# A change to a kernel

A Trainium2 kernel in raw Bass. Each change is traced through the code before it is run; then its result is given, and at the end why.

## The inputs

From the reference program:

~~~python
D_MODEL = 1024
BATCH = 1
SEQ = 256
DEPTH = 2
EPS = 1e-6
GRID_W = 64
D_MIX = D_MODEL
HEAD_DIM = 64
ATT_HEADS = (D_MIX // 2) // HEAD_DIM
ATT_KV_HEADS = 2
ATT_GROUP = ATT_HEADS // ATT_KV_HEADS
ATT_WIDTH = ATT_HEADS * HEAD_DIM
KV_WIDTH = ATT_KV_HEADS * HEAD_DIM
ATT_SCALE = HEAD_DIM ** -0.5
Q_BLOCK = 128
ROPE_THETA = 10000.0
ROPE_AXIS_DIM = HEAD_DIM // 2
HGRN_WIDTH = D_MIX // 4
HGRN_DK = 64
HGRN_DV = 64
HGRN_HEADS = HGRN_WIDTH // HGRN_DV
HGRN_CHUNK = 16
CONV_WIDTH = D_MIX - ATT_WIDTH - HGRN_WIDTH
CONV_KERNEL = 31
CONV_PAD = (CONV_KERNEL - 1) // 2
D_FF = 4 * D_MODEL
IN_COLS = ATT_WIDTH + 2 * KV_WIDTH + 5 * HGRN_WIDTH + 2 * CONV_WIDTH
N_A_LAYERS = DEPTH // 2
N_B_LAYERS = DEPTH - N_A_LAYERS
DN_ALPHA = (2.0 * DEPTH) ** 0.25
DN_BETA = (8.0 * DEPTH) ** -0.25
LN_EPS = 1e-5
HEAD_NORM_EPS = 1e-6
MIX_WIDTH = D_MODEL
MEM_LEN = 256
MEM_HEADS = 4
MEM_HEAD_DIM = D_MODEL // 16
MEM_WIDTH = MEM_HEADS * MEM_HEAD_DIM
GLA_HEADS = 4
GLA_GATE_RANK = 16
def setup_inputs(seed=0):
    out = dict(first_inputs(seed))
    for name, value in second_inputs(seed + 1).items():
        if name != "x":
            out[name + "_2"] = value
    return out
def setup_inputs(seed=0):
    import zlib
    import numpy as np
    out = dict(_drawn_inputs(seed))
    spreads = {}
    factors = {'q_norm': 5.952,
     'k_norm': 6.797,
     'conv_ln_b': 4.442,
     'a_b_gate_2': 8.0,
     'a_norm_g_2': 21.918}
    for name, (base, spread) in spreads.items():
        noise = np.random.default_rng([zlib.crc32(name.encode()), seed]).standard_normal(out[name].shape)
        drawn = base * np.exp(spread * noise) if base else spread * noise
        out[name] = jnp.asarray(drawn.astype(out[name].dtype))
    for name, factor in factors.items():
        out[name] = (out[name] * factor).astype(out[name].dtype)
    return out
~~~

## The kernel

This version passes the check below. Parts that the changes do not touch are left out, as marked.

~~~python
from contextlib import ExitStack
import numpy as np
import concourse.bass as bass
from concourse import mybir
F32 = mybir.dt.float32
BF16 = mybir.dt.bfloat16
F32R = mybir.dt.float32r
I32 = mybir.dt.int32
U32 = mybir.dt.uint32
ALU = mybir.AluOpType
# ... lines 11 to 16 stand in the diff
KT = D // P
DEPTH = 2
HP = 2048
SLOTS = 4
HEAD = 64
EPS = 1e-6
LN_EPS = 1e-5
HEADS = 4
LEVELS = 7
STEPS = LEVELS + 2
DIAGS = 12
TAPS_AT = [4, 4, 5, 4, 4, 4, 3, 3]
CONV_K = 31
CONV_PAD = 15
D_FF = 4096
GLA_H, GLA_K, GLA_V, GLA_C = 4, 96, 192, 64
MEM_H = 4
SLOT_H = 6
GROUPS = 3
DN_ALPHA = (2.0 * DEPTH) ** 0.25
NEG = -1.0e30
KEYS = 128
PH = 8
TOPK = 16
FULL, NARROW = 4, 4
CANDS = FULL * TOPK + (TOPK - FULL) * NARROW
PAIRS = KEYS // 2
AHEAD = 32
UNIT = 4
UNITS = TOK // UNIT
TABLE_AT = 12
TABLE_END = 24
GROUPS_IN = 2 * KT * (TABLE_END - TABLE_AT)
HOT = 2
STORE = 32
STORES = TOK // STORE
UPS = STORE // UNIT
GB = 8
GSTEPS = GB // 2
GLOADS = KEYS // GB
POOL_LO = 6
N_MEM = 2 * DEPTH
N_IN, N_OUT, N_UP, N_DOWN = 10, 4, 16, 16
N_FIRST = [N_IN + N_OUT + 1 + N_UP + N_DOWN + (1 if l == 0 else 0) for l in range(DEPTH)]
N_MIX2, N_WQ, N_DENSE, N_SHARED = [11, 10], 8, 2 * PAIRS, 6
N_OUT2 = [N_OUT + 1, N_OUT]
N_SECOND = [N_MIX2[l] + N_OUT2[l] + N_WQ + N_DENSE for l in range(DEPTH)]
HP_FIRST = [0, N_FIRST[0]]
HP_SHARED = sum(N_FIRST) + N_SECOND[0]
HP_SECOND = [sum(N_FIRST), HP_SHARED + N_SHARED]
HP_DENSE = [HP_SECOND[l] + N_MIX2[l] + N_OUT2[l] + N_WQ for l in range(DEPTH)]
HP_MEM = [HP_FIRST[0] + N_IN + N_OUT, HP_FIRST[1] - 1, HP_FIRST[1] + N_IN + N_OUT, HP_SECOND[0] + N_MIX2[0] + N_OUT]
N_HP = HP_SECOND[1] + N_SECOND[1]
def u_at(s):
    return s if s < AHEAD else 2 * s - AHEAD + 1
def units_at(s, q0, q1):
    g = 2 * KT * (s - TABLE_AT)
    return range(UNITS * (g + q0) // GROUPS_IN, UNITS * (g + q1) // GROUPS_IN) if TABLE_AT <= s < TABLE_END else range(0)
def v_at(s):
    return AHEAD + 2 * s if s < PAIRS - AHEAD else PAIRS + s
CONST = {}
_c = 0
for _n, _w in (("ident", 128), ("iota", 128), ("zero", 128), ("blk", 128), ("ones", 128), ("rot", 128),
               ("cos", 256), ("sin", 256), ("gscan", 64)):
    CONST[_n] = (_c, _c + _w)
    _c += _w
N_CONST = _c
PAR = {}
_c = 0
for _n, _w in (("norm_mix", 8), ("norm_mlp", 8), ("qg", 1), ("kg", 1), ("ng", 2), ("cw", 62), ("cb", 2),
               ("lng", 2), ("lnb", 2)):
    PAR[_n] = (_c, _c + _w)
    _c += _w
N_PAR = _c
class Steps:
    def __init__(self, eng, own):
        self.eng, self.own, self.count = eng, own, {}
    def mark(self, ins, s=None, n=1):
        s = self.own if s is None else s
        self.count[s.name] = self.count.get(s.name, 0) + n
        ins.then_inc(s, n)
        return self.count[s.name]
    def step(self, ins, s=None):
        s = self.own if s is None else s
        self.eng.wait_ge(s, self.mark(ins, s))
def build(nc, stream, x_in, mem_in, const_in, par_in, lb_in, par2_in, wg2_in, mask_in, lev_in, rows_in, sk_in, out):
    ctx = ExitStack()
    with ctx:
        sems = {}
        def sem(name):
            if name not in sems:
                sems[name] = ctx.enter_context(nc.semaphore(name))
            return sems[name]
        cursor = [(nc.sbuf_base + 63) // 64 * 64]
        end = nc.sbuf_usable_end // 64 * 64
        def at(name, shape, dt=F32, off=None):
            size = int(np.prod(shape[1:])) * (2 if dt == BF16 else 4)
            o = cursor[0] if off is None else off
            if off is None:
                cursor[0] += (size + 63) // 64 * 64
            assert o + size <= end, (name, o + size, end)
# ... lines 118 to 126 stand in the diff
        X = at("x", [P, TT, D])
        mix0 = cursor[0]
        LBS = at("lbs", [P, 16], off=end - 64)
        PR = at("pr", [P, DEPTH, N_PAR], off=end - 64 - 704)
        LB = at("lb", [P, DEPTH, 2, 2, 2], off=end - 64 - 704 - 64)
        top = end - 64 - 704 - 64
        E = at("e", [P, 2, 2 * TOK])
        F = at("f", [P, 2, 2 * TOK])
        MIXF = at("mixf", [P, KT, TOK], off=mix0)
        KS = at("ks", [P, 2, 2 * TOK])
        QS = at("qs", [P, 2, 2 * TOK])
        Q = at("q", [P, 2 * TOK])
        VR = at("vr", [P, TT, 256])
        GT = at("gt", [P, 2 * TOK])
        AC = at("ac", [P, 2 * TOK])
        EG = at("eg", [P, 2 * TOK])
        UP = at("up", [P, 2, TOK + 2 * CONV_PAD])
        W = at("w", [P, 2 * TOK])
        XX = at("xx", [P, 2, 2 * TOK])
        TB = at("tb", [P, 2 * TOK])
        ACC = at("acc", [P, 2 * TOK])
        SCN = at("scn", [P, 2 * TOK])
        TOT = [at("tot0", [P, 2, TOK]), at("tot1", [P, 2, TOK // 2])]
        SS = at("ss", [P, 2, 2, 512])
        DG = at("dg", [P, DIAGS, P])
        QK = at("qk", [P, 5, TOK])
        VA = at("va", [P, TT, P])
        r1 = cursor[0]
        QK2 = at("qk2", [P, 5, TOK])
        QK3 = at("qk3", [P, 5, TOK])
        LEV = at("lev", [P, LEVELS, 2, 64], off=top - 4 * LEVELS * 128)
        assert cursor[0] <= top - 4 * LEVELS * 128, (cursor[0], top)
        XS = at("xs", [P, TT, D], off=r1)
# ... lines 160 to 174 stand in the diff
        def par(l, name, i=0, n=1):
            c = PAR[name][0] + i
            return PR[:, l, c:c + n]
        def flat(t):
            return t.rearrange("p a b -> p (a b)")
        def halves(t, m):
            return t.rearrange("p (b s m) -> p b s m", s=2, m=m)
        cursor[0] = mix0
        ROWS = at("rows", [P, 2, D])
        MIX2 = at("mix2", [P, KT, TOK])
        KVL = at("kvl", [P, 1024])
        QM = at("qm", [P, 2, TOK])
        PM2 = at("pm2", [P, 2, 2, TOK])
        PT2 = at("pt2", [P, 2, 2, TOK])
        both = cursor[0]
        GO2 = at("go2", [P, TT, 768], off=both)
        GSQ = at("gsq", [P, GLA_V], off=both + 6144)
        GQ = at("gq", [P, 4, TOK])
        GK = at("gk", [P, 4, TOK])
        GV = at("gv", [P, TT, 768])
        GR = at("gr", [P, TT, 768])
        LG = at("lg", [P, 4, TOK])
        KTD = at("ktd", [P, 4, TOK], off=cursor[0] - 4096)
        GO = at("go", [P, TT, 768], off=cursor[0] - 4096)
        RG = at("rg", [P, TT, 768], off=cursor[0] + 2048)
        B = at("b", [P, 4, TOK])
        KE = at("ke", [P, 4, TOK])
        SM = at("sm", [P, 4, TOK], off=cursor[0] - 4096)
        QTD = at("qtd", [P, 4, TOK])
        QA = at("qa", [P, 4, 2 * GLA_C], off=both + 24576)
        QB = at("qb", [P, 4, GLA_C], off=both + 24576 + 2048)
        AT0 = at("at0", [P, 4, TOK])
        AT1 = at("at1", [P, 4, P])
        GM = at("gm", [P, P])
        WG2 = at("wg2", [P, 4 * GLA_K])
        P2 = at("p2", [P, 16])
        BL = at("bl", [P, 16])
        assert cursor[0] <= end
        EXA = at("exa", [P, 4, TOK], off=both - 8192)
        EXB = at("exb", [P, 4, TOK], off=both - 4096)
        cursor[0] = both
        QD = at("qd", [P, GROUPS * SLOT_H, TOK])
        KD = at("kd", [P, SLOT_H, TOK])
        VD = at("vd", [P, TT, 768])
        DM = at("dm", [P, TT, GROUPS * TOK])
        S3 = at("s3", [P, 2, GROUPS * TOK])
        PD = at("pd", [P, 2, 2, TOK])
        PTD = at("ptd", [P, 2, TOK])
        assert cursor[0] <= end
        x0 = mix0 - 8192
        slot = 2048
        topk0 = x0 + TABLE_AT * slot
        cursor[0] = topk0
        TFX = at("tfx", [P, 2, TT * PH, TOPK, TOPK], BF16, off=topk0)
        QP = at("qp", [P, 2 * PH, TOK])
        CD2 = at("cd2", [P, PH, CANDS], off=cursor[0])
        EQ = at("eq", [P, TT * PH, TOPK, TOPK], BF16, off=cursor[0] + 8192)
        SC = at("sc", [P, TT, 2 * PH, KEYS])
        S2 = at("s2", [P, TT, 2 * PH, KEYS], off=cursor[0])
        cd0 = cursor[0]
        CD = at("cd", [P, TT, PH, CANDS])
        BK = at("bk", [P, 4, TT * PH * TOPK], U32)
        BF = at("bf", [P, 4, TT * PH * TOPK])
        WIDE = at("wide", [P, TT * PH * TOPK])
        assert cursor[0] <= cd0 + 16384
        cursor[0] = cd0 + 16384
        TS = at("ts", [P, TT, 2 * PH, TOPK])
        TI = at("ti", [P, TT, 2 * PH, TOPK], U32)
        TF = at("tf", [P, TT, 2 * PH, TOPK])
        BS = at("bs", [P, TT * PH, TOPK])
        GX = at("gx", [P, TT * PH, TOPK])
        BJ = at("bj", [P, TT, PH, TOPK], U32)
        JF = at("jf", [P, 2, TT * PH, TOPK], BF16)
        GSUM = at("gsum", [P, TT * PH])
        SEL = at("sel", [P, 3, TT, PH * TOPK])
        SK = at("sk", [P, 2, KEYS])
        assert cursor[0] <= end
        free0 = cst0 + 4 * CONST["blk"][0]
        IOT = at("iot", [P, TOPK, TOPK], BF16, off=free0)
        PB = at("pb", [P, 2, TOK], off=free0 + 512)
        PF = at("pf", [P, TOK], off=free0 + 512 + 2048)
        assert free0 + 512 + 3072 <= cst0 + 4 * CONST["gscan"][0]
        NPF = at("npf", [P, UNITS], off=cst0 + 4 * CONST["gscan"][0])
        H = at("h", [P, AHEAD, 512], off=x0)
        STG = at("stg", [P, 2, KEYS, STORE], off=x0 + TABLE_END * slot)
# ... lines 260 to 265 stand in the diff
        cursor[0] = hot0
        OB = [at(f"ob{i}", [P, UNIT, KEYS]) for i in range(HOT)]
        OA = [at(f"oa{i}", [P, UNIT, KEYS]) for i in range(HOT)]
        assert cursor[0] <= end
        tab = [nc.dram_tensor(f"gate_table{l}", [STORES, KEYS, KEYS * STORE], F32).ap() for l in range(DEPTH)]
        x_scr = nc.dram_tensor("x_scratch", [P, TT, D], F32).ap()
        PS = [ctx.enter_context(nc.psum_tensor(f"lin{i}", [P, 512], F32)) for i in range(4)]
        M = [ctx.enter_context(nc.psum_tensor(f"m{i}", [P, 512], F32)) for i in range(4)]
        SB, TB2, OB2 = [M[0], M[1], PS[0]], [PS[2], PS[3]], [M[2], M[3]]
        mem_scr = nc.dram_tensor("mem_kv_scratch", [DEPTH, P, 1024], F32).ap()
        memt_scr = nc.dram_tensor("mem_turned_scratch", [2, P, KT * TOK], F32R).ap()
        raw_loaded = [sem(f"raw_loaded{i}") for i in range(SLOTS)]
        bank_free = [sem(f"bank_free{i}") for i in range(4)]
        hi_ready, lo_ready, hp_used = sem("hi_ready"), sem("lo_ready"), sem("hp_used")
        read_out = [True] * N_HP
        for l in range(DEPTH):
            for i in range(N_DOWN - 4):
                read_out[HP_FIRST[l] + N_IN + N_OUT + 1 + N_UP + i] = False
            for i in range(N_DENSE):
                read_out[HP_DENSE[l] + i] = False
        def reads_before(i):
            return sum(read_out[j] for j in range(i % 4, i, 4))
        def evicted(eng, i, it=0):
            eng.wait_ge(bank_free[i % 4], reads_before(i) + 1 + it)
        def tap_product(i):
            return (EG, AC)[i % 4 // 2][:, 256 * (i % 2):256 * (i % 2) + 256]
        block = ctx.enter_context(nc.Block())
        @block.sync
        def _(sp):
            sp.dma_start(X[:], x_in.rearrange("(t p) d -> p t d", p=P)).then_inc(sem("x_loaded"), 16)
            for i in range(SLOTS):
                if i == 1:
                    sp.wait_ge(sem("x_loaded"), 16)
                sp.dma_start(RAW[:, i, :], stream[i]).then_inc(raw_loaded[i], 16)
            rounds = N_HP // SLOTS
            with sp.Fori(1, rounds) as g:
                for i in range(SLOTS):
                    sp.wait_ge(lo_ready, g * SLOTS + (i + 1 - SLOTS))
                    sp.dma_start(RAW[:, i, :], stream[g * SLOTS + i]).then_inc(raw_loaded[i], 16)
            for i in range(SLOTS * rounds, N_HP):
                sp.wait_ge(lo_ready, i + 1 - SLOTS)
                sp.dma_start(RAW[:, i % SLOTS, :], stream[i]).then_inc(raw_loaded[i % SLOTS], 16)
            sp.wait_ge(sem("x_final"), 1)
            sp.dma_start(out.rearrange("(t p) d -> p t d", p=P), X[:]).then_inc(sem("out_stored"), 16)
            sp.wait_ge(sem("out_stored"), 16)
        def eight_heads_act(act, a, l, extra, between):
            def exps(n):
                g = 8 * l + n
                c = 16 + 8 * (n % 4)
                act.wait_ge(sem("nb_ready"), g + 1)
                if n >= 3:
                    act.wait_ge(sem("pt_done"), g - 2)
                for qt in range(2):
                    ins = act.activation(PM[:, n % 3, qt, :], SB[n % 3][:, 256 * qt:256 * qt + 256], ACT.Exp, scale=HEAD ** -0.5,
                                         bias=SMALL[:, c + 2 + qt:c + 3 + qt], accum_out=SMALL[:, c + 4 + qt:c + 5 + qt])
                a.mark(ins, sem("exp_ready"))
            def out_(n):
                act.wait_ge(sem("pv_done"), 8 * l + n + 1)
                o = 64 * (n // 4)
                a.mark(act.activation(MIXF[o:o + 64, n % 4, :], OB2[n % 2][o:o + 64, 0:256], ACT.Copy), sem("o_ready"))
            exps(0)
            exps(1)
            for n in range(8):
                g = 8 * l + n
                act.wait_ge(sem("pt_done"), g + 1)
                if n >= 2:
                    act.wait_ge(sem("pv_done"), g - 1)
                a.mark(act.activation(flat(PT[:, n % 2, :, :]), TB2[n % 2][:], ACT.Copy), sem("pt_ready"))
                if n + 2 < 8:
                    exps(n + 2)
                extra(n)
                if n >= 1:
                    out_(n - 1)
                between(n)
            out_(7)
            act.wait_ge(sem("o_ready"), 8 * l + 8)
        def attention_act(act, a, g0, heads, scale, dst, part, PM=PM, PT=PT, between=lambda n: None, panel=lambda n: None):
            def tail(n):
                g = g0 + n
                act.wait_ge(sem("pt_done"), g + 1)
# ... lines 346 to 368 left out
        def _(act):
# ... lines 370 to 395 left out
            def rms_rows(junk):
                for tt in range(TT):
                    a.step(act.activation(junk[:, tt, :], X[:, tt, :], ACT.Square, accum_out=SMALL[:, tt:tt + 1]))
                rstd(SMALL[:, 2:4], SMALL[:, 0:2], D, EPS, sem("row_rstd"))
# ... lines 400 to 405 left out
            def mem_evict(g):
                i = HP_MEM[g]
                act.wait_ge(hp_used, i + 1)
                act.activation(KVM[g][:], PS[i % 4][:], ACT.Copy).then_inc(bank_free[i % 4], 1)
                evicted(act, i)
                act.dma_start(mem_scr[g // 2][:, 512 * (g % 2):512 * (g % 2) + 512], KVM[g][:]).then_inc(sem("kvm_stored"), 16)
            act.wait_ge(sem("x_loaded"), 16)
            for l in range(DEPTH):
# ... lines 414 to 503 left out
                if l == 0:
                    for kp in range(4):
                        act.wait_ge(sem("mt_done"), kp + 1)
                        a.mark(act.activation(flat(MEMH[:, 2 * kp:2 * kp + 2, :]), M[kp][:], ACT.Copy), sem("memh_ready"))
# ... lines 508 to 511 left out
                rms_rows(XS2)
# ... lines 513 to 516 left out
                with act.Fori(0, N_UP // 4) as it:
                    for u in range(4):
                        hi(h1 + u + 3, it)
                        act.wait_ge(hp_used, h1 + u + 1 + it * 4)
                        act.wait_ge(sem("hid_ready"), 16 * l + u + 1 + it * 4)
                        act.activation(RB[:, u % 2, :], PS[(h1 + u) % 4][:], ACT.Relu).then_inc(bank_free[(h1 + u) % 4], 1)
                        evicted(act, h1 + u, it)
                        act.activation(flat(HH[:, bass.ds(it * 8 + 2 * u, 2), :]), RB[:, u % 2, :],
# ... lines 525 to 527 left out
            for l in range(DEPTH):
# ... lines 529 to 736 left out
                act.wait_ge(sem("kvm_stored"), 16 * N_MEM)
                for s in range(AHEAD):
                    turns = units_at(s, 0, 2 * KT)
# ... lines 740 to 830 left out
        def _(dve):
# ... lines 832 to 881 left out
            dve.memset(UP[:], 0.0).then_inc(sem("hid_ready"), 2)
            for l in range(DEPTH):
# ... lines 884 to 905 left out
                def step(st):
# ... lines 907 to 911 left out
                    for j in range(2):
# ... lines 913 to 916 left out
                        elif st <= LEVELS:
# ... lines 918 to 922 left out
                    if not 1 <= st <= LEVELS:
# ... lines 924 to 926 left out
                    for d in range(2):
                        tot = F[:, d, :] if n == 0 else TOT[(n - 1) % 2][:, d, 0:2 * TOK >> n]
                        tot = tot.rearrange("p (b s) -> p b s", s=2)
                        dve.wait_ge(sem("qs_ready"), 2 * ((LEVELS + 1) * l + n) + d + 1)
                        if st < LEVELS:
# ... lines 932 to 1010 left out
                if l == 0:
                    for kp in range(4):
                        dve.wait_ge(sem("memh_ready"), kp + 1)
                        m = slice(2 * kp, 2 * kp + 2)
                        v.mark(dve.tensor_tensor(flat(MEML[:, m, :]), M[kp][:], flat(MEMH[:, m, :].bitcast(F32)), ALU.subtract), sem("meml_ready"))
                residual(h0 + N_IN)
                h1 = h0 + N_IN + N_OUT + 1
                norm_rows(XS2, 2 * l + 2)
                xl_evict(1 + 2 * l, lambda k: par(l, "norm_mlp", k))
                lo_to(h1 + 3)
                with dve.Fori(0, N_UP // 4) as it:
                    for u in range(4):
                        lo(h1 + u + 3, it)
                        dve.wait_ge(bank_free[(h1 + u) % 4], reads_before(h1 + u) + 1 + it)
                        dve.tensor_tensor(SQ[:], RB[:, u % 2, :], RB[:, u % 2, :], ALU.mult).then_inc(sem("hsq2"), 1)
# ... lines 1026 to 1028 left out
                        dve.tensor_tensor(flat(HL[:, at_, :]), SQ[:], flat(HH[:, at_, :].bitcast(F32)), ALU.subtract)\
                           .then_inc(sem("hid_ready"), 1)
                        dve.wait_ge(sem("hid_ready"), 16 * l + u + 3 + it * 4)
                        if u == 3:
                            dve.wait_ge(sem("kvm_stored"), 16 * (2 * l + 1))
                            dve.wait_ge(sem("memt_stored"), 32)
# ... lines 1035 to 1067 left out
            for l in range(DEPTH):
# ... lines 1069 to 1305 left out
                for s in range(TABLE_AT, TABLE_END):
                    turns = units_at(s, 0, 2 * KT)
# ... lines 1308 to 1343 left out
        def _(pool):
# ... lines 1345 to 1359 left out
            turned = [t[:].rearrange("p k t -> p (k t)") for t in (MEMH, MEML)]
            add_products(0)
            pool.wait_ge(sem("memh_ready"), 4)
            pool.dma_start(memt_scr[0], turned[0]).then_inc(sem("memt_stored"), 16)
            pool.wait_ge(sem("meml_ready"), 4)
            pool.dma_start(memt_scr[1], turned[1]).then_inc(sem("memt_stored"), 16)
            pool.wait_ge(sem("memt_stored"), 32)
            for g in range(1, N_MEM):
# ... lines 1368 to 1391 left out
        def _(pe):
# ... lines 1393 to 1412 left out
            def half(i, modes, it=0, hh=XH, hl=XL, k0=0, first=True, last=True, between=lambda c: None, inst=None):
# ... lines 1414 to 1418 left out
                wh, wl = (t[s][:].rearrange("p (k n) -> p k n", k=KT) for t in (HI, LO))
                if modes == "rr":
                    for tt in range(TT):
                        if tt == 1:
                            between(0)
                        for k in range(KT):
                            operand(tt == 0, k)
                            ins = three(b[:, 256 * tt:256 * tt + 256], hh[:, k0 + k, P * tt:P * tt + P], hl[:, k0 + k, P * tt:P * tt + P],
                                        wh[:, k, :], wl[:, k, :], first and k == 0 and (last or tt == 0), last and k == KT - 1, skip_group_check=not (first and last))
                else:
                    for c, mode in enumerate(modes):
# ... lines 1430 to 1432 left out
                        if mode == "c":
                            for k in range(KT):
                                operand(c == 0, k)
                                ins = three(b[:, 256 * c:256 * c + 256], wh[:, k, n], wl[:, k, n], hh[:, k, :], hl[:, k, :], k == 0, k == KT - 1)
                        else:
                            for tt in range(TT):
                                for k in range(KT):
                                    ins = three(b[:, 256 * c + P * tt:256 * c + P * tt + P], hh[:, k, P * tt:P * tt + P], hl[:, k, P * tt:P * tt + P],
                                                wh[:, k, n], wl[:, k, n], k == 0, k == KT - 1)
                ins.then_inc(hp_used, 1)
                between(1)
            def wide(i, i0, n, hh, hl, k0, first, last, low={}):
                pe.wait_ge(lo_ready, i + 1)
                wh, wl = (t[i % SLOTS][:].rearrange("p (k n) -> p k n", k=KT // 2) for t in (HI, LO))
                for tt in range(TT):
# ... lines 1448 to 1450 left out
                    for k in (2, 3, 0, 1):
                        if k in low and tt == 0:
                            pe.wait_ge(sem("mix_low1"), low[k])
                        ins = three(PS[j % 4][:], hh[:, k0 + k, P * tt:P * tt + P], hl[:, k0 + k, P * tt:P * tt + P], wh[:, k, :], wl[:, k, :],
# ... lines 1455 to 1487 left out
            def mem_panel(g):
                pe.wait_ge(*((sem("meml_ready"), 4) if g == 0 else (sem("memt_loaded"), 32 * g)))
                half(HP_MEM[g], "rr" if g % 2 else "cc", hh=MEMH, hl=MEML)
            for l in range(DEPTH):
# ... lines 1492 to 1495 left out
                def products(st):
                    if st == 0:
                        pe.wait_ge(sem("ksum_ready"), l + 1)
                    else:
                        pe.wait_ge(sem("qs_ready"), 2 * ((LEVELS + 1) * l + st))
                        pe.wait_ge(sem("hsm_ready"), 2 * (STEPS * l + st))
                    last = [None, None]
                    for d in range(2):
                        for ht in range(2):
                            for tt in range(TT):
                                for j in range(2):
                                    o, c = slice(64 * j, 64 * j + 64), 256 * ht
                                    to = M[j][:, 256 * d + P * ht:256 * d + P * ht + P]
                                    if 1 <= st <= LEVELS:
# ... lines 1510 to 1518 left out
                def values(st):
                    pe.wait_ge(sem("hsm_ready"), 2 * (STEPS * l + st + 1))
                    last = [None, None]
                    for d in range(2):
                        for ht in range(2):
                            for tt in range(TT):
                                for j in range(2):
                                    o, c, h = slice(64 * j, 64 * j + 64), 256 * ht, 2 * ht + j
                                    sc = SS[:, st % 2, j, 256 * d + P * ht:256 * d + P * ht + P]
                                    if 1 <= st <= LEVELS:
# ... lines 1529 to 1532 left out
                                    elif tt == 0:
                                        query = c + P * (d if st == 0 else 1 - d)
                                        last[j] = pe.matmul(M[3][o, query:query + P], VR[:, d, 64 * h:64 * h + 64], sc, start=(st == 0 and d == 0 and ht == 0),
                                                            stop=(st > LEVELS), skip_group_check=True)
# ... lines 1537 to 1648 left out
                transposes(1 + 2 * l, XS2, lambda: pe.wait_ge(sem("rows_ready"), 2 * l + 2), 2)
# ... lines 1650 to 1653 left out
                for u in range(N_DOWN):
                    pe.wait_ge(sem("hid_ready"), 16 * l + 2 * (u // 2) + 4)
                    wide(h2 + u, h2, u % 2, HH, HL, 4 * (u // 2), u < 2, u >= N_DOWN - 2)
            k96 = slice(0, GLA_K)
            for l in range(DEPTH):
# ... lines 1659 to 1777 left out
                else:
# ... lines 1779 to 1813 left out
                    def out_half(u, tt):
# ... lines 1815 to 1820 left out
                        wh, wl = (t[(o + u) % SLOTS][:].rearrange("p (k n) -> p k n", k=KT // 2) for t in (HI, LO))
                        for k in range(KT // 2):
# ... lines 1823 to 1883 left out
                def expert_in(i, b, ready, it=0, between=lambda q: None):
# ... lines 1885 to 1887 left out
                    wh, wl = (t[(d0 + i) % SLOTS][:].rearrange("p (k n) -> p k n", k=KT) for t in (HI, LO))
                    for c in range(2):
                        n = slice(P * c, P * c + P)
                        for k in range(KT):
                            between(KT * c + k)
                            ins = three(b[:, 256 * c:256 * c + 256], wh[:, k, n], wl[:, k, n], XH[:, k, :], XL[:, k, :], k == 0, k == KT - 1)
# ... lines 1894 to 1933 left out
def _half_panels(w):
    n = w.shape[1]
    return w.reshape(KT, P, n // 256, 256).transpose(2, 1, 0, 3).reshape(n // 256, P, HP)
# ... lines 1937 to 1966 left out
    at = np.concatenate([[0], np.cumsum(sizes)])
# ... lines 1968 to 1998 left out
def layout_second(inp):
# ... lines 2000 to 2005 left out
    pad = np.zeros((D, 2 * GLA_H, P), np.float32)
    pad[:, :, :GLA_K] = wa[:, :2 * n_qk].reshape(D, 2 * GLA_H, GLA_K)
    pad[:, 0, GLA_K:GLA_K + 16] = wa[:, gate0:gate0 + 16]
    a_in = np.concatenate([pad.reshape(D, -1), wa[:, gate0 + 16:], wa[:, 2 * n_qk:gate0]], axis=1)
    wb, n_q = f("b_w_in_2")[0], GROUPS * SLOT_H * P
    b_in = np.concatenate([wb[:, n_q:], wb[:, :n_q].reshape(D, GROUPS, SLOT_H, P).transpose(0, 2, 1, 3).reshape(D, n_q)], axis=1)
    for l, w_in in enumerate([a_in, b_in]):
# ... lines 2013 to 2019 left out
        u = f("peer_u_2")[l].reshape(KEYS, PAIRS, 2, KT, P).transpose(1, 4, 3, 2, 0).reshape(PAIRS, P, HP)
        v = f("peer_v_2")[l].reshape(KEYS, PAIRS, 2, D).transpose(1, 0, 2, 3).reshape(PAIRS, P, HP)
# ... lines 2022 to 2032 left out
def _level_masks():
    j, c = np.arange(P)[:, None], np.arange(64)[None, :]
    m = [[(j // (2 << n) == c >> n) & ((j >> n) % 2 == d) for d in range(2)] for n in range(LEVELS)]
    return np.ascontiguousarray(np.array(m, np.float32).transpose(2, 0, 1, 3).reshape(P, LEVELS * 128))
# ... lines 2037 to 2041 left out
def kernel(**inputs):
# ... lines 2043 to 2052 left out
    out = nc.dram_tensor("out", (TOK, D), F32, kind="ExternalOutput").ap()
# ... lines 2054 to 2056 left out
    return np.asarray(r.results[0]["out"]).reshape(1, TOK, D)
~~~

## The check

Each version is built for the chip and then run in the instruction-level simulator with its race detector on. The run must end, and the outputs must be finite and agree with the reference within bounds. A version can fail by a data race, a semaphore race, a deadlock, NaN or inf, wrong values, a read of memory that it has not written, or a refusal by the build. The simulator fills memory that was never written with NaN and refuses most reads of bytes that still belong to an earlier tile. The race detector takes semaphore waits and drains, with what follows from them, as order. Queue order serves between TensorE's matmuls and transposes, except in the row-tile case below; on another engine it does not order a compute instruction's write after an earlier compute instruction's read, whatever the distance. It also counts as data races, when nothing orders them, two engines on one PSUM bank and 32-partition quadrant, reads included; two matmuls from different row tiles of one tiling mode into one bank and quadrant; and two Pool instructions in which different Q7 cores both read or both write the same 16 partitions, the cores being counted from each operand's start partition. A wait on an engine's compute instruction covers its earlier compute instructions. Most reads of SBUF or PSUM bytes last written under another tensor's name are refused, padding included.

## Change 1, to the kernel above

~~~diff
--- before.py
+++ after.py
@@ -11,6 +11,7 @@
 ACT = mybir.ActivationFunctionType
 AX = mybir.AxisListType
 P = 128
+LOW = 128
 TOK = 256
 TT = TOK // P
 D = 1024
@@ -118,9 +119,12 @@
             return nc.alloc_sbuf_tensor_at(name, list(shape), dt, offset=o)
         RAW = at("raw", [P, SLOTS, HP])
         HI = [at(f"hi{i}", [P, HP], F32R) for i in range(SLOTS)]
+        cursor[0] += LOW
         LO = [at(f"lo{i}", [P, HP], F32R) for i in range(SLOTS)]
+        cursor[0] += 192 - LOW
         XH = at("xh", [P, KT, TOK], F32R)
         XL = at("xl", [P, KT, TOK], F32R)
+        cursor[0] += 256 - LOW
         cst0 = cursor[0]
         CST = at("cst", [P, N_CONST])
         SMALL = at("small", [P, 112])
@@ -160,15 +164,15 @@
         PM = at("pm", [P, 3, 2, TOK], off=r1)
         PT = at("pt", [P, 2, 2, TOK], off=r1 + 6144)
         MEMR = at("memr", [P, TT, D], off=mix0 + 8192)
-        MEMH = at("memh", [P, KT, TOK], F32R, off=mix0 + 40960)
-        MEML = at("meml", [P, KT, TOK], F32R, off=mix0 + 49152)
-        KVM = [at(f"kvm{i}", [P, 512], off=mix0 + (57344 if i < 3 else 8192)) for i in range(N_MEM)]
+        MEMH = at("memh", [P, KT, TOK], F32R, off=mix0 + 40960 + LOW)
+        MEML = at("meml", [P, KT, TOK], F32R, off=mix0 + 49152 + LOW)
+        KVM = [at(f"kvm{i}", [P, 512], off=mix0 + (57344 + LOW if i < 3 else 8192)) for i in range(N_MEM)]
         HH = at("hh", [P, 32, TOK], F32R, off=mix0)
-        HL = at("hl", [P, 32, TOK], F32R, off=mix0 + 32768)
-        RB = at("rb", [P, 2, 2 * TOK], off=mix0 + 65536)
-        SQ = at("sq", [P, 2 * TOK], off=mix0 + 65536 + 4096)
-        XS2 = at("xs2", [P, TT, D], off=mix0 + 65536)
-        assert mix0 + 65536 + 8192 <= top - 4 * LEVELS * 128
+        HL = at("hl", [P, 32, TOK], F32R, off=mix0 + 32768 + LOW)
+        RB = at("rb", [P, 2, 2 * TOK], off=mix0 + 65536 + LOW)
+        SQ = at("sq", [P, 2 * TOK], off=mix0 + 65536 + LOW + 4096)
+        XS2 = at("xs2", [P, TT, D], off=mix0 + 65536 + LOW)
+        assert mix0 + 65536 + LOW + 8192 <= top - 4 * LEVELS * 128
         def cst(name):
             a, b = CONST[name]
             return CST[:, a:b]
@@ -260,6 +264,7 @@
         cursor[0] = x0 + AHEAD * slot
         hot0 = x0 + TABLE_END * slot + 2 * 4 * KEYS * STORE
         AH = [at(f"ah{i}", [P, 512], F32R) for i in range(2)]
+        cursor[0] += LOW
         AL = [at(f"al{i}", [P, 512], F32R) for i in range(2)]
         G = [at(f"g{i}", [P, STORES, GB, STORE]) for i in range(2)]
         assert cursor[0] <= end
~~~

### Trace

Step 1. The hunks in order.
- Hunk 1 adds `LOW = 128`, a byte count.
- Hunk 2 puts 128 bytes before the `LO` tiles, 64 after them and 128 after `XL`. `cst0`, `X`, `mix0` and `x0` therefore rise by 320.
- Hunk 3 moves `MEMH`, `MEML`, `KVM[0..2]`, `HL`, `RB`, `SQ` and `XS2` by 128 relative to `mix0`. `HH`, `MEMR` and `KVM[3]` stay, and the assert follows.
- Hunk 4 puts 128 bytes between `AH` and `AL`, so `AL` and `G` move by 128. `hot0` (for `OB` and `OA`) stays.
No semaphore, PSUM bank, shape, index or instruction changes.

Step 2. Space in bytes, from the aligned base. RAW, HI and LO take 3 x 32768, and XH and XL 2 x 8192, so 114688. CST is 1344 x 4 = 5376, SMALL 448 and X 8192. `mix0` was base+128704 and is now base+129024; `x0` is now base+120832.
- First phase: `QK3` ends at mix0+75008, LEV takes 3584 and the top tables 832: base+208448 must not exceed `end`.
- Dense attention: 30720 + 49152 = 79872, so base+208896.
- Top-k: x0+88128, so base+208960.
- Gates: 65536 + 8192 + 128 + 16384 = 90240, so base+211072. Before it was base+210624.
The Trainium skill gives 224 KiB less 16 KiB of DMA scratch per partition on trn2, which is 212992. That leaves 1920 bytes for the base and rounding. `nc.sbuf_base` is not printed, but nothing shown makes it large. `XS2` ends at mix0+73856, below LEV by the same sums. Space fits unless the base exceeds 1920.

Step 3. Alignment. Every pad (128, 64, 128) and offset is a multiple of 64, so 4-byte operands stay aligned. Partition starts do not move, so quadrants and row tiles are as before. No hardware rule is touched.

Step 4. Is `HL` still clear of its neighbours? `HH` covers 0..32768 from mix0, `HL` 32896..65664, `RB` 65664..69760, `SQ` 69760..71808 and `XS2` 65664..73856. `HL` stops exactly where `RB` and `XS2` begin. The gap 32768..32896 is not read through any of these names.

Step 5. `MEMH` and `HL` alias on purpose. `MEMH` sits at 41088, which is `HL` offset 8192, tile 8, as before. `HL` trip it=0 writes tiles 0..7, up to 41088. At u == 3 DVE passes `dve.wait_ge(sem("memt_stored"), 32)` before trip 1 writes tile 8. `KVM[0..2]` is `HL` offset 24576, tile 24, written in trip 3 after `kvm_stored` reached 16 or 48. Middle and last trips keep the same relation, since both sides moved by 128.

Step 6. First-phase tiles under the moved names. `SS` is 44288..52480, `DG` 52480..58624, `QK` 58624..63744, `QK3` 69888..75008 and `PT` 70912..75008.
- `MEMH` (41088..49280) gains 128 bytes of `SS[:, 1, 0]`, of which it already held 768 bytes.
- `MEML` (to 57472) gains bytes of `DG[9]`, which it already held in part.
- `KVM` (to 59520) gains bytes of `QK` plane 0, whose second half it already touched.
- `HL` gains 65536..65664, in `QK2`, `PM` and `XS`; it already held the start of `QK2` and `XS`.
- `XS2` gains 73728..73856, in `QK3` plane 3 and `PT[:, 1]`, both already covered.
No new first-phase pair of tiles with its own lifetime appears. `UP`, at 26624..28928, lies wholly under the unmoved `HH`.

Step 7. Second-phase tiles. `both` is mix0+30720. Do any edges that used to touch now cross?
- `AT1` starts at mix0+71680, the old end of `SQ`; they now share 128 bytes.
- `GM` starts at mix0+73728, the old end of `XS2`; they now share 128 bytes.
- `QB` and `RG` start at both+26624 = mix0+57344, the old end of `MEML`; `MEML` now covers their first 128 bytes.
These pairs are new and need an order.

Step 8. `AT1` against `SQ`. `SQ` is last read in the last MLP hidden trip of layer 1, by the subtraction that marks `hid_ready`. PE waits `hid_ready` before the down product, whose result leads to the second phase and its scores. `AT1` belongs to that phase's attention, so data dependence carries the order.

Step 9. `GM` against `XS2`. `XS2` is last read by `transposes(1 + 2 * l, XS2, ...)` in layer 1. The write of `GM` is in left-out lines. Its bytes also lay under `PT` and `QK3`, so it had to wait at least for layer 1's attention; whether it waits past the transposes is not visible. A load beside `ROWS` at mix0, which lies under `HH`, would have to wait for the down products, which follow them. The suspicion stays open but has no printed line behind it.

Step 10. `MEML` against `QB` and `RG`. `HP_MEM[3]` lies after the output panels of the second loop's layer 0, so the turned memory is reloaded there. `MEMH`/`MEML` already overlapped `GV`, `GR`, `LG`, `KTD`, `GO` and `QA`, the last two ending at or up to both+26624, so the reload had to wait for the attention output's readers. `QB` sits under `RG`, and `RG` is the gate paired with `GO` in the final product. A wait on the finished `GO2` or a later step covers both; a wait only on an earlier reading of `GO` would not. Lines 1368 to 1391 hold the waits and are left out.

Step 11. `G[0]` now covers x0+73856..82048 and `OB[0]` starts at x0+81920: a new 128-byte overlap. Can a gate load hit a one-hot still in use? `G` has shape `[P, STORES, GB, STORE]`, so each load reads all 8 stores of `tab[l]`. The Trainium skill says a DMA that reads what another wrote must wait for its completion semaphore. Those stores follow the `STG` fill, which follows the products that read `OB` and `OA`. That chain closes the load side.
In the other direction, layer 1's `OB` writes already waited for layer 0's last `G[1]` reads, since `G[1]` covered `OB`. With 16 loads alternating, the last is `G[1]` (15 % 2), and its reads follow the final `G[0]` use. The extra bytes of `G[0]` also meet `BJ`, a top-k index tile consumed before the table is built.

Step 12. `AL[0]` is x0+69760..71808 and `AL[1]` ends at x0+73856, where `G[0]` starts. Both lay within `STG`'s second buffer (65536..81920), and still do. `H` ends at x0+65536 and does not move.

Step 13. Weighing. Values cannot change if lifetimes hold, and no wait moved, so no deadlock or semaphore race can arise. The printed lines show no certain fault. The riskiest new access is the reload into `MEML` over `RG` and `QB`, then the `GM` bytes under `XS2`; both depend on left-out waits and could give a data race. The riskiest access in the printed code, `G[0]` over `OB[0]`, is closed by the shape `[P, STORES, GB, STORE]`. The forecast is that the version will pass, with a race as the main alternative.

Verdict before the run: it passes the check (chance of passing: 69 in 100).

### Result

The version passed the check. It also gave the right result on a Trainium2 chip.

## Why change 1 passed

A near version failed with a data race:

~~~text
RaceCondition: Single-core race (core 0)
WRITE(hl_102) without proper synchronization with prior op READ(memh_95) that updates memt_stored to 16, but this WRITE only waited on memt_stored >= 0. The prior op is SDMA packets on SWDGE queue 0 (qPoolDynamic) engines 0,1,2,3,4,5,6,7,8,9,10,11,12,13,14,15 (#2 on engine 0).
Prior Instruction I-8221 :  PL DMACopy wait:S[memh_ready]>=4 out=[dt.float32r@mem_turned_scratch_set:[[2048, 128], [1, 2048]]] in=[dt.float32r@memh_95_set:[[2048, 128], [1, 2048]]] queue=qPoolDynamic mode=Copy oob_is_err=True cce_op=AluOpType.bypass single_packet=False ant_dge_precooked=False  update:S[memt_stored]+=16
[cut]
~~~

From that version to this one:

~~~diff
--- before.py
+++ after.py
@@ -165,5 +165,5 @@
         PT = at("pt", [P, 2, 2, TOK], off=r1 + 6144)
         MEMR = at("memr", [P, TT, D], off=mix0 + 8192)
-        MEMH = at("memh", [P, KT, TOK], F32R, off=mix0 + 40960)
+        MEMH = at("memh", [P, KT, TOK], F32R, off=mix0 + 40960 + LOW)
         MEML = at("meml", [P, KT, TOK], F32R, off=mix0 + 49152 + LOW)
         KVM = [at(f"kvm{i}", [P, 512], off=mix0 + (57344 + LOW if i < 3 else 8192)) for i in range(N_MEM)]
~~~

The easiest place to break is the edge between the first eight tiles of `HL` and `MEMH`. Trip 0 of the `N_UP // 4` loop writes `HL` tiles 0 to 7, 1024 bytes each: mix0+32896 to mix0+41088. That DVE loop reaches `dve.wait_ge(sem("memt_stored"), 32)` only at `u == 3`, after its `HL` subtraction. So none of trip 0's `HL` writes is guarded by it, while the Pool DMA of `turned[0]` may still be reading `MEMH`.

The line that keeps this right is `off=mix0 + 40960 + LOW`. It starts `MEMH` at mix0+41088, exactly tile 8, whose first write in trip 1 follows the wait. `MEML` and `KVM[0..2]` start higher and fall under the same loop's waits.

The near version left `MEMH` at mix0+40960 while `HL` had moved by 128. The last 128 bytes of tile 7 then lay on `MEMH`. The message names that pair: `WRITE(hl_102)` against `READ(memh_95)` by the Pool DMA that raises `memt_stored` to 16, with the write having waited only for `memt_stored >= 0`. Likely it is the `u == 3` subtraction of layer 0.

The rule comes from the code and the message: a write over bytes a DMA still reads must be ordered after that read, here by a wait on that DMA's semaphore. The Trainium skill likewise has the DMA's full completion count as the ordering an author has.

The trace in hindsight. Step 5 decided it: `MEMH` at 41088 is `HL` offset 8192, tile 8, and the wait precedes trip 1. That is the edge the near version broke. 

Step 7's list of new overlaps is incomplete: `KVM[0..2]` now ends at mix0+59520, 128 bytes into `KE` and `SM`, and `XS2` ends 128 bytes into `PD`.

Steps 9 and 10 rested on left-out waits; the pass shows no race for `GM` over `XS2`, or for `MEML` over `RG` and `QB`, in the checked run. It also settles step 2's open base: the kernel fits. The separate chip run gave the right result.

To carry over. When overlaid buffers are shifted and a loop's wait guards only its later trips, recompute each edge in bytes: the buffer still being read must start no earlier than the first tile written after the wait.
